# A change to a kernel

A Trainium2 kernel in raw Bass. Each change is traced through the code before it is run; then its result is given, and at the end why.

## The inputs

From the reference program:

~~~python
D_MODEL = 1024
BATCH = 1
SEQ = 256
DEPTH = 1
MEM_LEN = 256
D_CONV = D_MODEL
CONV_KERNEL = 31
D_SHORT = D_MODEL
SHORT_KERNEL = 3
D_POOL = D_MODEL
POOL_WINDOWS = (2, 4, 8, 16)
N_POOL_GROUPS = 4
POOL_GROUP = D_POOL // N_POOL_GROUPS
N_BRANCHES = 3
D_IN_PROJ = 2 * D_CONV + 3 * D_SHORT + D_POOL + N_BRANCHES * D_MODEL
N_XHEADS = 4
XHEAD_DIM = D_MODEL // N_XHEADS
N_EXPERTS = 32
TOP_K = 4
D_EXPERT = D_MODEL
SWIGLU_LIMIT = 7.0
SWIGLU_ALPHA = 1.702
EXPERT_BLOCK = 128
DEEPNORM_ALPHA = float((2 * DEPTH) ** 0.25)
DEEPNORM_BETA = float((8 * DEPTH) ** -0.25)
LN_EPS = 1e-5
DEPTH_2 = 2
HEAD_DIM = 64
N_SB_HEADS = 8
N_MOBA_HEADS = 8
N_ATT_HEADS = N_SB_HEADS + N_MOBA_HEADS
ATT_W = N_ATT_HEADS * HEAD_DIM
SB_QBLOCK = 128
MOBA_BLOCK = 256
MOBA_TOPK = 3
MOBA_QBLOCK = 32
N_RET_HEADS = 4
RET_DK = D_MODEL // N_RET_HEADS
RET_DV = 2 * RET_DK
RET_QK_W = N_RET_HEADS * RET_DK
RET_V_W = N_RET_HEADS * RET_DV
RET_CHUNK = 128
D_FF = -(-8 * D_MODEL // 768) * 256
def setup_inputs(seed=0):
    out = dict(first_inputs(seed))
    for name, value in second_inputs(seed + 1).items():
        if name != "x":
            out[name + "_2"] = value
    return out
def setup_inputs(seed=0):
    import zlib
    import numpy as np
    out = dict(_drawn_inputs(seed))
    spreads = {}
    factors = {'mem_ln_g': 4.962,
     'mem_ln_b': 2.891,
     'ln_a_b': 4.214,
     'b_a_out': 3.791,
     'b_gu': 8.0,
     'b_down': 8.0,
     'ret_gn_2': 2.883}
    for name, (base, spread) in spreads.items():
        noise = np.random.default_rng([zlib.crc32(name.encode()), seed]).standard_normal(out[name].shape)
        drawn = base * np.exp(spread * noise) if base else spread * noise
        out[name] = __import__('jax').numpy.asarray(drawn.astype(out[name].dtype))
    for name, factor in factors.items():
        out[name] = (out[name] * factor).astype(out[name].dtype)
    return out
~~~

## The kernel

This version passes the check below. Parts that the changes do not touch are left out, as marked.

~~~python
from contextlib import ExitStack
import concourse.bass as bass
import numpy as np
from concourse import mybir
F32 = mybir.dt.float32
F32R = mybir.dt.float32r
I32 = mybir.dt.int32
U32 = mybir.dt.uint32
ALU = mybir.AluOpType
ACT = mybir.ActivationFunctionType
AX_X = mybir.AxisListType.X
P = 128
D = 1024
T = 256
DC = D // P
TT = T // P
# ... lines 17 to 21 left out
BANKS = 4
TAPS_A, TAPS_B = 31, 3
WINDOWS = (2, 4, 8, 16)
XHEADS, XD = 4, 256
# ... lines 26 to 32 left out
FF = 2816
FC = FF // P
HD = 64
RH, RV = 4, 512
# ... lines 37 to 40 left out
PCOL, NPARAM = {}, 0
# ... lines 42 to 47 left out
C1, NC1, C2, NC2 = {}, 0, {}, 0
# ... lines 49 to 62 left out
class Plan:
    def __init__(self):
        self.tiles = []
        self.units = []
        self.groups = 0
        self.products = 0
        self.done = {}
# ... lines 70 to 82 left out
    def block(self, parts, rows=D, token=False):
        b = Block()
        b.kc = rows // P
        b.groups = [self.groups, self.groups + 1]
        self.groups += 2
        b.units = []
        for k0 in range(0, rows, D):
            k1 = min(k0 + D, rows)
            cut, at = [], 0
            for w, c0, n in parts:
                cut.append((w[k0:k1, c0:c0 + n], at, (k1 - k0) // P))
                at += n
            t = self.tile(cut)
            for j in range(2):
                u = Unit()
                u.n, u.tile, u.j, u.token = len(self.units), t, j, token
                u.kc = (k1 - k0) // P // (2 if token else 1)
                u.k_in = j * u.kc if token else 0
                u.k0 = k0 // P + u.k_in
                self.products += 2 if token else 1
                u.done = self.products
                self.units.append(u)
                b.units.append(u)
            t.freed = [("mm_done", self.products)]
        for j, g in enumerate(b.groups):
            last = b.units[-1] if token else b.units[-2 + j]
            self.done[g], self.unit_of[g] = last.done - (1 - j if token else 0), last.n
        return b
    def turn(self):
        b = Block()
        b.groups = [self.groups + q for q in range(4)]
# ... lines 114 to 118 left out
def build_program(nc, a, consts1, consts2, decay, params, rows, out):
    with ExitStack() as ctx:
        def sb(name, shape, dt=F32):
            return ctx.enter_context(nc.sbuf_tensor(name, shape, dt))
        sems = {}
        def sem(name):
            if name not in sems:
                sems[name] = ctx.enter_context(nc.semaphore(name))
            return sems[name]
        bank = [ctx.enter_context(nc.psum_tensor(f"bank{i}", [P, 512], F32)) for i in range(4)]
        pair = [ctx.enter_context(nc.psum_tensor(f"pair{i}", [P, 1024], F32)) for i in range(2)]
# ... lines 130 to 141 left out
        arena = sb("arena", [P, 9 * DC * T])
        arena_at = nc.sbuf_base - 9 * DC * T * 4
        arena_r = alias("arena_r", [P, 9 * DC * T], arena_at)
        a_pad = sb("a_pad", [P, DC, T + TAPS_A - 1])
        cv_pad = sb("cv_pad", [P, DC, T + TAPS_B - 1])
        par = sb("par", [P, NPARAM])
# ... lines 148 to 154 stand in the diff
        silu_c = sb("silu_c", [P, DC + 32])
        rows4 = sb("rows4", [P, 1])
        mod = sb("mod", [P, 96])
        gscale = sb("gscale", [P, 4 * DC])
# ... lines 159 to 161 left out
        def split_big(i, chunks=DC, at=0):
            o = i * DC * T + at
            return arena_r[:, o:o + chunks * T].rearrange("p (c t) -> p c t", c=chunks)
        def pc(name, i=0, n=1):
            return par[:, PCOL[name] + i:PCOL[name] + i + n]
        def k1(name, n=P):
            return c1[:, C1[name]:C1[name] + n]
        ident = k1("ident")
# ... lines 170 to 186 left out
        plan = Plan()
        w_in = a["w_in"][0]
        O_SIG, O_GB, O_GC, O_V, O_POOL, O_G = D, 2 * D, 3 * D, 4 * D, 5 * D, 6 * D
# ... lines 190 to 214 left out
            pool_tile.freed = [("mm_done", plan.products)]
# ... lines 216 to 245 left out
        N1, PRODUCTS1, UNITS1 = len(plan.tiles), plan.products, len(plan.units)
        qkv_w, ret_w = a["att_w_qkv_2"][0], a["ret_w_in_2"][0]
        turn_h = [plan.turn()]
        aq, ak, av, ada_group = [], [], [], {}
# ... lines 250 to 255 stand in the diff
        aq.append(plan.block([(qkv_w, 0, 512)]))
        ak.append(plan.block([(qkv_w, D, 512)]))
        av.append(plan.block([(qkv_w, 2 * D, 512)], token=True))
        plan_ada()
        aq.append(plan.block([(qkv_w, 512, 512)]))
# ... lines 261 to 283 left out
        def plan_feed_forward(layer):
            w = a["ffn_w_gate_up_2"][layer]
            turn_h.append(plan.turn())
            gate_up.append([])
            for i in range(FC // 2):
                gate_up[layer].append(plan.block([(w, 256 * i, 256), (w, FF + 256 * i, 256)]))
            down.append([plan.block([(a["ffn_w_down_2"][layer], 512 * i, 512)], rows=FF, token=True) for i in range(2)])
        plan_feed_forward(0)
        turn_h.append(plan.turn())
# ... lines 293 to 299 stand in the diff
        loaded = [sem(f"loaded{i}") for i in range(RING)]
        evac = [sem(f"evacuated{i}") for i in range(BANKS)]
        mloaded = [sem(f"expert_loaded{i}") for i in range(ERING)]
        m_tile = [sem(f"expert_taken{i}") for i in range(ERING)]
# ... lines 304 to 324 left out
        def wait_evac(eng, g):
            eng.wait_ge(evac[g % BANKS], g // BANKS + 1)
        def wait_evac_all(eng, blocks):
            gs = [g for b in blocks for g in b.groups]
            for g in gs[-BANKS:]:
                wait_evac(eng, g)
# ... lines 331 to 334 left out
        def cut(o, n):
            return arena[:, o:o + n]
# ... lines 337 to 356 left out
        negm, den, rden, cmax, over = (cut(r1 + 352 + 2 * k, 2) for k in range(5))
        MAXIT = T // CAP * NEXP
        pos_of, gate_of = (cut(r1 + 384 + 256 * k, 2 * MAXIT).rearrange("p (i e) -> p i e", i=2) for k in range(2))
        idx = sb("idx", [P, 2, 8], U32)
        nrounds = sb("nrounds", [P, 2], I32)
# ... lines 362 to 368 stand in the diff
        prob = [cut(scratch + 512 * h, 512) for h in range(XHEADS)]
        pT = [cut(DC * T + 512 * h, 512) for h in range(XHEADS)]
        xmax, xneg, xsum, xrec = (small[:, 8 * k:8 * k + 8] for k in range(4))
        bmax, bneg, bsum = ([small[:, 32 + 8 * j + 4 * k:36 + 8 * j + 4 * k] for k in range(2)] for j in range(3))
        stats = small[:, 0:24].rearrange("p (i b s) -> p i b s", i=TT, b=2)
        moments, rms2 = small[:, 24:28].rearrange("p (i m) -> p i m", i=TT), small[:, 28:30]
        inv, warm = small[:, 30:32], small[:, 63:64]
        NSB = 8
        attn2, q2, kk2 = big(1), big(3), big(4)
# ... lines 378 to 395 stand in the diff
            return ada_bank(i)[:, 0:4] if i >= 12 else bank[7][:, 4 * i:4 * i + 4]
        rows_1, rows_2, rows_3 = (arena[:, k * DC * T:(k + 1) * DC * T] for k in (6, 4, 8))
        row_end = cut(17408, D)
        gate_row, gate_diag = cut(2 * DC * T, D), cut(2 * DC * T + D, D)
        gated = [cut(DC * T + 512 * i, 512) for i in range(2)]
# ... lines 401 to 407 left out
        splits = {}
        def split(name, src, high, low):
            splits[name] = (len(splits) + 1, src, high, low)
            return high, low, 2 * len(splits)
        sx = split("x", xT, x_high[:, :, :], x_low[:, :, :])
        s_gb = split("gate_b", gate_b, split_big(5), split_big(4))
        s_mem = split("mem", memT, split_big(1), split_big(5))
        s_conv = split("conv", conv, split_big(3), split_big(2))
        s_m = split("mix", m_sum, split_big(2), split_big(7))
        s_x1 = split("x1", x1T, x_high[:, :, :], x_low[:, :, :])
        s_attn = split("attn", attn, x_high[:, :, :], x_low[:, :, :])
# ... lines 419 to 425 stand in the diff
            return slice(0, n), slice(n, 2 * n)
        def units_of(*blocks):
            return [u.n for b in blocks for u in b.units]
# ... lines 429 to 448 left out
        block = ctx.enter_context(nc.Block())
        @block.sync
        def _(sp):
            sp.dma_start(xT[:, 0:4, :], a["xT"][0:512, :].rearrange("(c p) t -> p c t", p=P)).then_inc(sem("x_in"), 16)
            sp.dma_start(xT[:, 4:8, :], a["xT"][512:D, :].rearrange("(c p) t -> p c t", p=P)).then_inc(sem("x_in"), 16)
            def load_tile(t):
                if t.n >= RING and not N1 <= t.n < N1 + RING:
                    for name, value in plan.tiles[t.n - RING].freed:
                        sp.wait_ge(sem(name), value)
# ... lines 458 to 465 left out
            sp.dma_start(par[:, :], params).then_inc(sem("par_in"), 16)
            for t in plan.tiles[1:4]:
                load_tile(t)
            sp.dma_start(mem_tok, a["mem"].rearrange("(i p) f -> p i f", p=P)).then_inc(sem("mem_in"), 16)
            sp.dma_start(x_tok, a["x"].rearrange("(i p) f -> p i f", p=P)).then_inc(sem("x_tok_in"), 16)
            sp.dma_start(c1[:, :], consts1).then_inc(sem("c1_in"), 16)
            for t in plan.tiles[4:N1]:
                if t.n == xv[1].units[0].tile.n:
                    sp.wait_ge(sem("mixed"), 12)
                    sp.dma_start(rows_1, rows[:, 0:2 * D]).then_inc(sem("rows_in"), 16)
                if t.n == xo[1].units[0].tile.n:
                    sp.wait_ge(sem("x_scores"), XHEADS)
                    sp.dma_start(rows_2, rows[:, 2 * D:4 * D]).then_inc(sem("rows_in"), 16)
                load_tile(t)
            def gu_tile(e, k):
                src = a["w_gu"][0][e, 2 * P * k:2 * P * (k + 1), :]
                sp.dma_start(gu_ring[k], src.rearrange("(k p) n -> p k n", p=P)).then_inc(mloaded[k], 16)
            def down_tile(e, k):
                src = a["w_down"][0][e, 4 * P * k:4 * P * (k + 1), :]
                sp.dma_start(down_ring[k], src.rearrange("(k p) n -> p k n", p=P)).then_inc(mloaded[4 + k], 16)
            final = {n % RING: n for n in range(N1)}
            for k in sorted(final, key=final.get) + list(range(RING, ERING)):
                if final.get(k) == xo[0].units[0].tile.n:
                    sp.wait_ge(sem("x_split"), s_attn[2])
                    sp.dma_start(rw, a["router_w"][0].rearrange("(k p) e -> p k e", p=P)).then_inc(sem("router_in"), 16)
                    sp.dma_start(bdown[0:NEXP, :], a["b_down"][0]).then_inc(sem("router_in"), 16)
                if k < RING:
                    for name, value in plan.tiles[final[k]].freed:
                        sp.wait_ge(sem(name), value)
                else:
                    sp.wait_ge(sem("mm_done"), PRODUCTS1)
# ... lines 497 to 500 left out
            sp.wait_ge(sem("h_tok"), 2)
            sp.dma_start(rows_3, rows[:, 4 * D:6 * D]).then_inc(sem("rows_in"), 16)
            sp.dma_start(c2[:, 0:NC2], consts2).then_inc(sem("c2_in"), 16)
            sp.dma_start(dec, decay.rearrange("p (h t) -> p h t", h=RH)).then_inc(sem("c2_in"), 16)
            sp.wait_ge(sem("rounds_ready"), 1)
            n = sp.value_load(nrounds[0:1, 0:1], min_val=1, max_val=T // CAP)
            for k in range(RING):
                sp.wait_ge(m_tile[k], 1)
                gu_tile(1, k)
            rest = sp.value_load(nrounds[0:1, 1:2], min_val=NEXP - 2, max_val=T // CAP * NEXP - 2)
            with sp.Fori(0, rest) as e:
                for k in range(RING):
                    sp.wait_ge(m_tile[k], e + 2)
                    gu_tile((e + 2) % NEXP, k)
                for k in range(2):
                    sp.wait_ge(m_tile[RING + k], e + 1)
                    down_tile((e + 1) % NEXP, k)
            for k in range(2):
                sp.wait_ge(m_tile[RING + k], rest + 1)
                down_tile(NEXP - 1, k)
            for t in plan.tiles[N1:]:
# ... lines 522 to 528 stand in the diff
                sp.wait_ge(sem("out_ready"), i + 1)
                sp.dma_start(out[i * P:(i + 1) * P, :], out_tok[:, i, :]).then_inc(sem("out_stored"), 16)
            sp.wait_ge(sem("out_stored"), 16 * TT)
        @block.tensor
        def _(pe):
            def open_group(g):
                if g >= BANKS:
                    pe.wait_ge(evac[g % BANKS], g // BANKS)
                return bank[g % BANKS]
            def arrived(t):
                pe.wait_ge(loaded[t.slot], t.loaded)
            def split_ready(name):
                pe.wait_ge(sem("x_split"), 2 * splits[name][0] - 1)
            def feature(b, x, units=(0, 1, 2, 3, 4, 5)):
                for u in [b.units[i] for i in units if i < len(b.units)]:
                    g = b.groups[u.j]
                    acc_bank = open_group(g) if u.k0 == 0 else bank[g % BANKS]
                    pe.wait_ge(sem("w_low"), u.n + 1)
                    high, low = high_part(u), low_part(u)
                    for ch in range(2):
                        for k in range(u.kc):
                            kk = u.k0 + k
                            if ch == 0 and u.j == 0 and kk == b.kc // 2 and x[2]:
                                pe.wait_ge(sem("x_split"), x[2])
                            for n, (w, xs) in enumerate(((high, x[0]), (high, x[1]), (low, x[0]))):
                                mm = pe.matmul(acc_bank[:, ch * T:(ch + 1) * T], w[:, k, ch * P:(ch + 1) * P],
# ... lines 555 to 561 stand in the diff
                        acc_bank = open_group(g) if u.k0 == 0 else bank[g % BANKS]
                        if i == 0:
                            pe.wait_ge(sem("w_low"), u.n + 1)
                        for k in range(u.kc):
# ... lines 566 to 573 stand in the diff
                        mm.then_inc(sem("mm_done"), 1)
            def turn(t):
                for i in range(TT):
                    pe.wait_ge(sem("tok_ready"), TT * t.n + i + 1)
                    for q, g in enumerate(t.block.groups):
# ... lines 579 to 583 left out
                        if i == TT - 1:
                            mm.then_inc(sem("mm_done"), 1)
# ... lines 586 to 616 left out
            pe.wait_ge(sem("consts_set"), 3)
# ... lines 618 to 635 left out
                    mm.then_inc(sem("mm_done"), 1)
# ... lines 637 to 730 left out
            pe.wait_ge(sem("mod_ready"), 1)
# ... lines 732 to 827 left out
            def causal_out(dst, v_cols, probs, n_rows=P):
                pe.matmul(dst[:, 0:T], v_cols(0), probs[:, 0:T], start=True, stop=False)
                return pe.matmul(dst[:, P:T], v_cols(1), probs[:, T:T + P], start=False, stop=True)
# ... lines 831 to 974 left out
            def feed_forward(layer):
                turn(t_h[2 * layer + 1])
                split_ready(("h1", "h3")[layer])
                for i, b in enumerate(gate_up[layer]):
                    feature(b, s_h[2 * layer + 1])
# ... lines 980 to 1036 stand in the diff
            steps = [0]
            def link(ins):
                steps[0] += 1
                ins.then_inc(sem("act_step"), 1)
                act.wait_ge(sem("act_step"), steps[0])
            highs = [0]
            def high_until(n):
                while highs[0] <= n:
                    u = plan.units[highs[0]]
                    act.wait_ge(loaded[u.tile.slot], u.tile.loaded)
                    if u.n >= HIGHS:
                        act.wait_ge(sem("mm_done"), plan.units[u.n - HIGHS].done)
                    nc.scalar.activation(high_part(u), raw_part(u), ACT.Copy).then_inc(sem("w_high"), 1)
                    highs[0] += 1
            def split_high(name, turned=None, which=(0, 1)):
                n, src, high, _ = splits[name]
                if n > 1:
                    act.wait_ge(sem("x_split"), 2 * (n - 1))
                for i in which:
                    c = halves(src)[i]
                    if turned:
# ... lines 1058 to 1065 stand in the diff
                    high_until(ahead(g))
                act.wait_ge(sem("mm_done"), plan.done[g])
            def group(g, op):
                complete(g)
                for ch in range(2):
                    ins = op(ch, bank[g % BANKS][:, ch * T:(ch + 1) * T])
                ins.then_inc(evac[g % BANKS], 1)
            def copy_group(g, dst):
                complete(g)
                nc.scalar.activation(dst, bank[g % BANKS][:, :], ACT.Copy).then_inc(evac[g % BANKS], 1)
            stds = [0]
            def roots(eps_col, centre=True):
                for i in range(TT):
                    stds[0] += 1
                    act.wait_ge(sem("spread"), stds[0])
                    nc.scalar.activation(inv[:, i:i + 1], moments[:, i, 1:2] if centre else rms2[:, i:i + 1], ACT.Sqrt,
                                         bias=eps[:, eps_col:eps_col + 1]).then_inc(sem("std"), 1)
# ... lines 1083 to 1088 left out
            def gate_row_in(n):
                for o in range(2):
                    act.wait_ge(sem("gate_mm"), 2 * n + o + 1)
                    nc.scalar.activation(gate_row[:, 512 * o:512 * (o + 1)], bank[4 + o][:, :],
                                         ACT.Copy).then_inc(sem("gate_row"), 1)
# ... lines 1094 to 1097 left out
            def copy_tokens(blocks, dst):
                for i, b in enumerate(blocks):
                    for j, g in enumerate(b.groups):
                        copy_group(g, dst[:, j, 512 * i:512 * i + 512])
            def norm_square(n, blocks=None):
                if n.c:
                    act.wait_ge(sem("ln_cen"), n.c)
                for i, c in enumerate(halves(n.src)):
                    if blocks:
                        wait_evac_all(act, blocks[i:i + 1])
                    nc.scalar.activation(n.sq[:, c, :], n.src[:, c, :], ACT.Square).then_inc(sem("ln_sq"), 1)
            def norm_std(n):
# ... lines 1110 to 1112 left out
                nc.scalar.activation(rstd[:, :], bank[5][:, 0:T], ACT.Sqrt, bias=n.eps).then_inc(sem("ln_std"), 1)
            def ada_take(i):
# ... lines 1115 to 1117 left out
                nc.scalar.activation(ada_acc[i % 2], ada_bank(i)[:, :], ACT.Copy).then_inc(sem("ada_taken"), 1)
            act.wait_ge(sem("consts_set"), 3)
# ... lines 1120 to 1142 left out
            for i, b in enumerate(pi):
                for j, g in enumerate(b.groups):
                    group(g, lambda ch, ps: nc.scalar.activation(
                        pool_in[:, 4 * i + 2 * j + ch, PADW:], ps, ACT.Identity,
                        bias=pc("b_in", O_POOL // P + 4 * i + 2 * j + ch)))
            for i, b in enumerate(gb):
                for j, g in enumerate(b.groups):
                    group(g, lambda ch, ps: nc.scalar.activation(
                        gate_b[:, 4 * i + 2 * j + ch, :], ps, ACT.Identity,
                        bias=pc("b_in", O_GB // P + 4 * i + 2 * j + ch)))
            high_until(units_of(branch_gate["c", 0])[1])
            act.wait_ge(sem("pooled_ready"), len(WINDOWS))
            def branch_gates(name, k, i, off, dst):
                for j, g in enumerate(branch_gate[name, i].groups):
# ... lines 1157 to 1159 left out
                    group(g, lambda ch, ps: nc.scalar.activation(
                        dst[n % len(dst)][:, ch * T:(ch + 1) * T], ps, ACT.Sigmoid,
                        bias=pc("b_in", (O_G + off) // P + 4 * i + 2 * j + ch)))
# ... lines 1163 to 1224 left out
            for h in range(XHEADS):
                act.wait_ge(sem("x_max"), h + 1)
                for i in range(TT):
                    ins = nc.scalar.activation(half(prob[h])[:, i, :], bank[h][:, i * T:(i + 1) * T], ACT.Exp,
                                               bias=xneg[:, 2 * h + i:2 * h + i + 1], scale=XD ** -0.5,
# ... lines 1230 to 1310 left out
                        act.wait_ge(sem("ff_hidden"), m - 1)
# ... lines 1312 to 1410 left out
            high_until(units_of(rq[0])[1])
            ready_roots()
            roots(1, False)
            turn_out(t_h[2])
# ... lines 1415 to 1443 stand in the diff
            high_until(len(plan.units) - 1)
            ready_roots()
            roots(1, False)
        @block.vector
        def _(dve):
            steps = [0]
            def link(ins):
                steps[0] += 1
                ins.then_inc(sem("dve_step"), 1)
                dve.wait_ge(sem("dve_step"), steps[0])
            V = nc.vector
            lows = [0]
            def low_until(n):
                while lows[0] <= n:
                    u = plan.units[lows[0]]
                    dve.wait_ge(sem("w_high"), u.n + 1)
                    V.tensor_tensor(low_part(u), raw_part(u), high_part(u).bitcast(F32), ALU.subtract).then_inc(sem("w_low"), 1)
                    lows[0] += 1
            def split_low(name, which=(0, 1)):
                n, src, high, low = splits[name]
                for i in which:
                    c = halves(src)[i]
                    dve.wait_ge(sem("x_high"), 2 * n - 1 + i)
                    V.tensor_tensor(low[:, c, :], src[:, c, :], high[:, c, :].bitcast(F32),
                                    ALU.subtract).then_inc(sem("x_split"), 1)
            def bcast(b, n):
                return b.rearrange("p (o t) -> p o t", o=1).to_broadcast([P, n, T])
            def norm_centre(n):
                dve.wait_ge(sem("ln_mean"), n.c)
                V.tensor_tensor(n.src, n.src, bcast(bank[4][:, 0:T], DC), ALU.subtract).then_inc(sem("ln_cen"), 1)
# ... lines 1474 to 1491 left out
            def conv_until(n):
                while taps[0] < n:
                    m = taps[0]
                    pair, tap, c = m // (2 * TAPS_A), m % (2 * TAPS_A) // 2, 2 * (m // (2 * TAPS_A)) + m % 2
                    if tap == 0:
                        wait_evac(dve, glu[pair].groups[1])
# ... lines 1498 to 1517 left out
            def measure(i, b, src):
                V.bn_stats(stats[:, i, b, :], src[:, i, 512 * b:512 * (b + 1)]).then_inc(sem("measured"), 1)
# ... lines 1520 to 1546 left out
            def turn_out(t):
                for q in (2, 3):
                    g = t.block.groups[q]
                    dve.wait_ge(sem("mm_done"), plan.done[g])
# ... lines 1551 to 1554 left out
                    ins.then_inc(evac[g % BANKS], 1)
            def add_tokens(blocks, op, then):
                for o, b in enumerate(blocks):
                    for i, g in enumerate(b.groups):
                        low_until(ahead(g))
                        dve.wait_ge(sem("mm_done"), plan.done[g])
                        op(x_tok[:, i, 512 * o:512 * (o + 1)], bank[g % BANKS][:, :], o).then_inc(evac[g % BANKS], 1)
# ... lines 1562 to 1565 left out
            def affine(i, src, row, dst, scale=None):
                sl = src[:, i, :]
                g, b = row[:, 0:D], row[:, D:2 * D]
                if scale is None:
                    link(V.tensor_tensor(dst[:, i, :], sl, g, ALU.mult))
                    return V.tensor_tensor(dst[:, i, :], dst[:, i, :], b, ALU.add)
                link(V.scalar_tensor_tensor(out=dst[:, i, :], in0=sl, scalar=scale, in1=g, op0=ALU.mult, op1=ALU.mult))
# ... lines 1573 to 1580 stand in the diff
            V.memset(silu_c[:, :], 0.0).then_inc(sem("silu_zero"), 1)
            split_low("x")
            dve.wait_ge(sem("par_in"), 16)
            for i, b in enumerate(glu):
# ... lines 1585 to 1587 left out
                dve.wait_ge(sem("mm_done"), plan.done[g])
# ... lines 1589 to 1593 left out
                ins.then_inc(evac[g % BANKS], 1)
# ... lines 1595 to 1602 left out
            V.tensor_reduce(rows4[:, :], ident[:, 0:P:32], AX_X, ALU.add).then_inc(sem("rows4"), 1)
# ... lines 1604 to 1665 left out
                ins.then_inc(sem("mod_ready"), 1)
# ... lines 1667 to 1751 left out
            def activate(it, b):
# ... lines 1753 to 1756 left out
                bias = par[:, bass.ds(e * 16 + (PCOL["b_gu"] + 8 * b), 8)].rearrange(
# ... lines 1758 to 1813 left out
            dve.wait_ge(sem("mod_ready"), 1)
# ... lines 1815 to 1909 left out
            soft_scale(3)
            for i in range(18, 21):
                ada_in(i)
            split_low("attn2", (1,))
# ... lines 1914 to 1920 stand in the diff
                    ins = V.tensor_scalar(gate_diag[:, c * P:(c + 1) * P], ident, mcol(layer, j)(c), None, ALU.mult)
                    if c % 4 == 3:
                        ins.then_inc(sem("gate_diag"), 1)
# ... lines 1924 to 1930 left out
            def feed_forward(layer):
# ... lines 1932 to 1935 left out
                for i, b in enumerate(gate_up[layer]):
# ... lines 1937 to 1939 left out
                    dve.wait_ge(sem("mm_done"), plan.done[g])
                    V.tensor_tensor(ff_h[i % 2], bank[g % BANKS][:, :], ff_s[i % 2],
                                    ALU.mult).then_inc(evac[g % BANKS], 1)
# ... lines 1943 to 1945 left out
                    V.tensor_tensor(low, half(ff_h[i % 2]), high.bitcast(F32),
                                    ALU.subtract).then_inc(sem("ff_hidden"), 1)
# ... lines 1948 to 1966 left out
            for n_, (X, blocks) in enumerate(((q2, rq), (kk2, rk))):
# ... lines 1968 to 1971 left out
                cos, sin = bcast(k2("ret_cos", T), RH), bcast(k2("ret_sin", T), RH)
                link(V.tensor_tensor(rot_t[0], x2, sin, ALU.mult))
                link(V.tensor_tensor(rot_t[1], x1, sin, ALU.mult))
                link(V.tensor_tensor(x1, x1, cos, ALU.mult))
                link(V.tensor_tensor(x2, x2, cos, ALU.mult))
# ... lines 1977 to 2014 stand in the diff
        def _(pool):
            steps = [0]
            def link(ins):
                steps[0] += 1
                ins.then_inc(sem("pool_step"), 1)
                pool.wait_ge(sem("pool_step"), steps[0])
            G = nc.gpsimd
            G.memset(a_pad[:, :, 0:TAPS_A - 1], 0.0).then_inc(sem("pads_zero"), 1)
            G.memset(cv_pad[:, :, 0:TAPS_B - 1], 0.0).then_inc(sem("pads_zero"), 1)
# ... lines 2024 to 2032 left out
            for k, w in enumerate(WINDOWS):
# ... lines 2034 to 2044 left out
                G.tensor_tensor(pooled[:, 2 * k:2 * k + 2, :], pooled[:, 2 * k:2 * k + 2, :], u[:, :, PADW:],
                                ALU.subtract).then_inc(sem("pooled_ready"), 1)
# ... lines 2047 to 2071 left out
def _constants():
# ... lines 2073 to 2084 left out
    ret, rope = angles(XD, i), angles(HD, i % (HD // 2))
# ... lines 2086 to 2125 left out
~~~

## The check

Each version is built for the chip and then run in the instruction-level simulator with its race detector on. The run must end, and the outputs must be finite and agree with the reference within bounds. A version can fail by a data race, a semaphore race, a deadlock, NaN or inf, wrong values, a read of memory that it has not written, or a refusal by the build. The simulator fills memory that was never written with NaN and refuses most reads of bytes that still belong to an earlier tile.

## Change 1, to the kernel above

~~~diff
--- before.py
+++ after.py
@@ -148,7 +148,6 @@
         c1 = sb("c1", [P, NC1])
         ones = sb("ones", [P, P])
         mean_w = sb("mean_w", [P, P])
-        mean_v = sb("mean_v", [P, P])
         eps = sb("eps", [P, 3])
         rstd = sb("rstd", [P, T])
         small = sb("small", [P, 64])
@@ -250,6 +249,12 @@
         def plan_groups(n):
             plan.groups += n
             return [plan.groups - n + k for k in range(n)]
+        def plan_products(n):
+            gs = plan_groups(n)
+            for g in gs:
+                plan.products += 1
+                plan.done[g] = plan.products
+            return gs
         def plan_ada():
             ada_group[len(ada)] = plan_groups(1)[0]
             ada_tiles(1)
@@ -293,7 +298,10 @@
         rq = [plan.block([(ret_w, 512 * i, 512)]) for i in range(2)]
         rk = [plan.block([(ret_w, D + 512 * i, 512)]) for i in range(2)]
         rv = [plan.block([(ret_w, 2 * D + 512 * i, 512)], token=True) for i in range(4)]
-        rg = [plan.block([(ret_w, 4 * D + 512 * i, 512)]) for i in range(4)]
+        rg, ret_turn = [], []
+        for i in range(RH):
+            rg.append(plan.block([(ret_w, 4 * D + 512 * i, 512)]))
+            ret_turn.append(plan_products(2))
         ro = [plan.block([(a["ret_w_o_2"][0], 512 * i, 512)], rows=2 * D, token=True) for i in range(2)]
         plan_feed_forward(1)
         plan.stop()
@@ -362,7 +370,7 @@
         c2 = a_pad[:, :, :].rearrange("p c t -> p (c t)")
         soft_t = [c2[:, NC2:NC2 + 768].rearrange("p (h n) -> p h n", h=2),
                   cv_pad[:, :, :].rearrange("p c t -> p (c t)")[:, RH * T:RH * T + 768].rearrange("p (h n) -> p h n", h=2)]
-        att_a = [c2[:, NC2 + 384 * i:NC2 + 384 * (i + 1)] for i in range(2)]
+        inner = [t[:, j, :] for t in soft_t for j in range(2)]
         dec = cv_pad[:, :, :].rearrange("p c t -> p (c t)")[:, 0:RH * T].rearrange("p (h t) -> p h t", h=RH)
         def k2(name, n=P):
             return c2[:, C2[name]:C2[name] + n]
@@ -378,18 +386,19 @@
         v2 = big(5).rearrange("p c t -> p (c t)").rearrange("p (i f) -> p i f", i=TT)
         v2r = cut(5 * DC * T, 2 * DC * T).rearrange("p (i f) -> p i f", i=TT)
         hidden = (split_big(3, FC), split_big(3, FC, FC * T), None)
-        ret_split = (split_big(3, 16), split_big(3, 16, FC * T))
+        ret_split = (split_big(3, 16), split_big(5, 16), None)
         def pairs(o, n):
             return [cut(o + 768 * k, 768).rearrange("p (h n) -> p h n", h=2) for k in range(n)]
         a_z, a_e, soft = pairs(6 * DC * T, 4), pairs(6 * DC * T + 3072, 4), pairs(2 * DC * T, 2)
         rope_t = cut(2 * DC * T + 1536, 512)
         ff_s = [cut(DC * T + 512 * i, 512) for i in range(2)]
         ff_h = [cut(DC * T + 1024 + 512 * i, 512) for i in range(2)]
-        ret_o = cut(DC * T, 2 * DC * T).rearrange("p (c t) -> p c t", c=16)
+        ret_x = cut(DC * T, 2 * DC * T).rearrange("p (i f) -> p i f", i=TT)
         ret_g = cut(7 * DC * T, 2 * DC * T).rearrange("p (c t) -> p c t", c=16)
-        ret_sq = cut(3 * DC * T, 2 * DC * T).rearrange("p (c t) -> p c t", c=16)
         rot_t = [cut(DC * T + 1024 * i, 1024).rearrange("p (h t) -> p h t", h=RH) for i in range(2)]
-        gn_std = cv_pad[:, :, :].rearrange("p c t -> p (c t)")[:, RH * T:2 * RH * T].rearrange("p (h t) -> p h t", h=RH)
+        gn_stats = rstd[:, 0:48].rearrange("p (h i s) -> p h i s", h=RH, i=TT)
+        gn_moments = rstd[:, 48:64].rearrange("p (h i m) -> p h i m", h=RH, i=TT)
+        gn_inv, gn_shift = (rstd[:, 64 + 8 * k:72 + 8 * k].rearrange("p (h i) -> p h i", h=RH) for k in range(2))
         def ada_bank(i):
             return bank[6] if i < 12 else bank[ada_group[i] % BANKS]
         def ada_cols(i):
@@ -419,7 +428,6 @@
         s_h = [split("h0", big(2), x_high[:, :, :], x_low[:, :, :])]
         s_attn2 = split("attn2", attn2, x_high[:, :, :], x_low[:, :, :])
         s_h += [split("h1", big(2), x_high[:, :, :], x_low[:, :, :]), split("h2", big(2), x_high[:, :, :], x_low[:, :, :])]
-        s_ret = split("ret", ret_o, *ret_split)
         s_h.append(split("h3", big(2), x_high[:, :, :], x_low[:, :, :]))
         def halves(x):
             n = x.shape[1] // 2
@@ -522,7 +530,7 @@
                 if t.n < N1 + RING:
                     sp.wait_ge(m_tile[t.slot], n * NEXP)
                 if t.n == down[1][0].units[0].tile.n:
-                    sp.wait_ge(sem("gn_out"), 2)
+                    sp.wait_ge(sem("ret_split"), RH)
                     sp.dma_start(row_end, rows[:, 6 * D:7 * D]).then_inc(sem("rows_in"), 16)
                 load_tile(t)
             for i in range(TT):
@@ -555,7 +563,7 @@
                                                xs[:, kk, :], start=kk + ch + n == 0, stop=kk == b.kc - 1 and n == 2,
                                                skip_group_check=True)
                     mm.then_inc(sem("mm_done"), 1)
-            def token(b, x, hidden_of=None, units=(0, 1, 2, 3, 4, 5)):
+            def token(b, x, ready=None, units=(0, 1, 2, 3, 4, 5)):
                 for u in [b.units[i] for i in units if i < len(b.units)]:
                     high, low = high_part(u), low_part(u)
                     for i, g in enumerate(b.groups):
@@ -566,8 +574,9 @@
                             kk = u.k0 + k
                             if i == 0 and kk == b.kc // 2 and x[2]:
                                 pe.wait_ge(sem("x_split"), x[2])
-                            if i == 0 and hidden_of is not None:
-                                pe.wait_ge(sem("ff_hidden"), hidden_of + kk // 2 + 1)
+                            if i == 0 and ready is not None:
+                                name, before, chunks = ready
+                                pe.wait_ge(sem(name), before + kk // chunks + 1)
                             for n, (xs, w) in enumerate(((x[0], high), (x[0], low), (x[1], high))):
                                 mm = pe.matmul(acc_bank[:, :], xs[:, kk, i * P:(i + 1) * P], w[:, k, :],
                                                start=kk + n == 0, stop=kk == b.kc - 1 and n == 2)
@@ -980,57 +989,59 @@
                     if i == 0:
                         gate_rows(2 * layer + 1)
                 for b in down[layer]:
-                    token(b, hidden, layer * (FC // 2))
+                    token(b, hidden, ("ff_hidden", layer * (FC // 2), 2))
             feed_forward(0)
             turn(t_h[2])
             split_ready("h2")
             for b in rq + rk:
                 feature(b, s_h[2])
-            for b in rv:
-                token(b, s_h[2])
-            for b in rg:
-                feature(b, s_h[2])
-            pe.wait_ge(sem("mod_ready"), 2)
+            def ret_scores(h):
+                for k in range(2):
+                    pe.matmul(bank[4 + h][:, 0:T], kk2[:, 2 * h + k, 0:P], q2[:, 2 * h + k, :], start=k == 0, stop=k == 1)
+                for k in range(2):
+                    mm = pe.matmul(bank[4 + h][:, T:T + P], kk2[:, 2 * h + k, P:T], q2[:, 2 * h + k, P:T], start=k == 0,
+                                   stop=k == 1)
+                mm.then_inc(sem("ret_s"), 1)
+            def ret_out(h):
+                pe.wait_ge(sem("ret_inner"), (2, 4, 3, 4)[h])
+                wait_evac_all(pe, rv[h:h + 1])
+                if h >= 2:
+                    pe.wait_ge(sem("gn_x"), h - 1)
+                o = [bank[4 + 2 * (h % 2) + i][:, :] for i in range(TT)]
+                v0, v1 = (v2r[:, i, RV * h:RV * (h + 1)] for i in range(TT))
+                pe.matmul(o[0], inner[h][:, 0:P], v0, start=True, stop=True)
+                pe.matmul(o[1], inner[h][:, P:T], v0, start=True, stop=False)
+                pe.matmul(o[1], inner[h][:, T:T + P], v1, start=False, stop=True).then_inc(sem("ret_omm"), 1)
+            def ret_turned(h):
+                pe.wait_ge(sem("gn_x"), h + 1)
+                for q, g in enumerate(ret_turn[h]):
+                    dst = open_group(g)
+                    for ch in range(2):
+                        for i in range(TT):
+                            f = RV * h + P * (2 * q + ch)
+                            mm = pe.transpose(dst[:, ch * T + i * P:ch * T + (i + 1) * P], ret_x[:, i, f:f + P], ident)
+                    mm.then_inc(sem("mm_done"), 1)
+            token(rv[0], s_h[2])
+            token(rv[1], s_h[2])
             pe.wait_ge(sem("ret_rot"), 2)
-            wait_evac_all(pe, rv + rg)
-            for i in range(RH + 1):
-                if i < RH:
-                    b = bank[4 + i % 2]
-                    if i >= 2:
-                        pe.wait_ge(sem("ret_inner"), i - 1)
-                    for k in range(2):
-                        pe.matmul(b[:, 0:T], kk2[:, 2 * i + k, 0:P], q2[:, 2 * i + k, :], start=k == 0, stop=k == 1)
-                    for k in range(2):
-                        mm = pe.matmul(b[:, T:T + P], kk2[:, 2 * i + k, P:T], q2[:, 2 * i + k, P:T], start=k == 0,
-                                       stop=k == 1)
-                    mm.then_inc(sem("ret_s"), 1)
-                if i >= 1:
-                    h = i - 1
-                    pe.wait_ge(sem("ret_inner"), h + 1)
-                    for cp in range(2):
-                        n_ = 2 * h + cp
-                        if n_ >= 2:
-                            pe.wait_ge(sem("ret_o"), n_ - 1)
-                        for ch in range(2):
-                            f = RV * h + P * (2 * cp + ch)
-                            mm = causal_out(bank[6 + n_ % 2][:, ch * T:(ch + 1) * T],
-                                            lambda j: v2r[:, j, f:f + P], att_a[h % 2])
-                        mm.then_inc(sem("ret_omm"), 1)
-            pe.wait_ge(sem("ret_o"), 2 * RH)
-            for src, done, need in ((ret_o, "gn_mean", None), (ret_sq, "gn_var", "gn_sq")):
-                for h in range(RH):
-                    b = bank[(4 if done == "gn_mean" else 6) + h // 2]
-                    if need:
-                        pe.wait_ge(sem(need), h + 1)
-                    for c in range(4):
-                        mm = pe.matmul(b[:, (h % 2) * T:(h % 2 + 1) * T], mean_v[:, :], src[:, 4 * h + c, :],
-                                       start=c == 0, stop=c == 3)
-                    if h % 2:
-                        mm.then_inc(sem(done), 1)
-            split_ready("ret")
+            for h in range(RH):
+                ret_scores(h)
+            token(rv[2], s_h[2])
+            ret_out(0)
+            token(rv[3], s_h[2], units=(0,))
+            ret_out(1)
+            token(rv[3], s_h[2], units=(1,))
+            ret_out(2)
+            feature(rg[0], s_h[2], units=(0,))
+            ret_out(3)
+            feature(rg[0], s_h[2], units=(1,))
+            ret_turned(0)
+            for h in range(1, RH):
+                feature(rg[h], s_h[2])
+                ret_turned(h)
+            token(ro[0], ret_split, ("ret_split", 0, 4))
             gate_rows(2)
-            for b in ro:
-                token(b, s_ret)
+            token(ro[1], ret_split, ("ret_split", 0, 4))
             feed_forward(1)
         @block.scalar
         def _(act):
@@ -1058,8 +1069,6 @@
                         act.wait_ge(sem("mm_done"), plan.done[turned.groups[3]])
                         wait_evac(act, turned.groups[2 * i])
                         wait_evac(act, turned.groups[2 * i + 1])
-                    if name == "ret":
-                        act.wait_ge(sem("gn_out"), i + 1)
                     nc.scalar.activation(high[:, c, :], src[:, c, :], ACT.Copy).then_inc(sem("x_high"), 1)
             def complete(g):
                 if g in plan.unit_of:
@@ -1415,29 +1424,49 @@
             split_high("h2", turn_h[2])
             copy_features(rq, q2)
             copy_features(rk, kk2)
-            copy_tokens(rv, v2r)
-            for i, b in enumerate(rg):
-                for j, g in enumerate(b.groups):
-                    complete(g)
-                    c = 4 * i + 2 * j
-                    nc.scalar.activation(ret_g[:, c:c + 2, :].rearrange("p c t -> p (c t)"), bank[g % BANKS][:, :],
-                                         ACT.Silu).then_inc(evac[g % BANKS], 1)
+            def gn_root(h):
+                act.wait_ge(sem("gn_spread"), h + 1)
+                nc.scalar.activation(gn_inv[:, h, :], gn_moments[:, h, :, 1], ACT.Sqrt,
+                                     bias=eps[:, 2:3]).then_inc(sem("gn_std"), 1)
+            def gn_normalise(h):
+                act.wait_ge(sem("gn_inv"), h + 1)
+                for i in range(TT):
+                    ins = nc.scalar.activation(ret_x[:, i, RV * h:RV * (h + 1)], bank[4 + 2 * (h % 2) + i][:, :],
+                                               ACT.Identity, scale=gn_inv[:, h, i:i + 1], bias=gn_shift[:, h, i:i + 1])
+                ins.then_inc(sem("gn_x"), 1)
+            def ret_silu(h, j):
+                g, c = rg[h].groups[j], 4 * h + 2 * j
+                complete(g)
+                nc.scalar.activation(ret_g[:, c:c + 2, :].rearrange("p c t -> p (c t)"), bank[g % BANKS][:, :],
+                                     ACT.Silu).then_inc(evac[g % BANKS], 1)
+            def ret_high(h):
+                act.wait_ge(sem("ret_gated"), h + 1)
+                nc.scalar.activation(ret_split[0][:, 4 * h:4 * h + 4, :], ret_g[:, 4 * h:4 * h + 4, :],
+                                     ACT.Copy).then_inc(sem("ret_high"), 1)
+            for i in range(3):
+                for j, g in enumerate(rv[i].groups):
+                    copy_group(g, v2r[:, j, RV * i:RV * (i + 1)])
+            gn_root(0)
+            high_until(units_of(rg[0])[0])
+            gn_normalise(0)
+            for j, g in enumerate(rv[3].groups):
+                copy_group(g, v2r[:, j, RV * 3:RV * 4])
+            gn_root(1)
+            gn_normalise(1)
+            gn_root(2)
+            high_until(units_of(rg[1])[0])
+            gn_normalise(2)
+            ret_silu(0, 0)
+            gn_root(3)
+            high_until(units_of(rg[1])[1])
+            gn_normalise(3)
+            ret_silu(0, 1)
+            ret_high(0)
+            for h in range(1, RH):
+                for j in range(2):
+                    ret_silu(h, j)
+                ret_high(h)
             high_until(units_of(ro[0])[1])
-            for n_ in range(2 * RH):
-                act.wait_ge(sem("ret_omm"), n_ + 1)
-                if n_ == 0:
-                    act.wait_ge(sem("ret_rot"), 2)
-                nc.scalar.activation(ret_o[:, 2 * n_:2 * n_ + 2, :].rearrange("p c t -> p (c t)"),
-                                     bank[6 + n_ % 2][:, :], ACT.Copy).then_inc(sem("ret_o"), 1)
-            for h in range(RH):
-                act.wait_ge(sem("gn_cen"), h + 1)
-                nc.scalar.activation(ret_sq[:, 4 * h:4 * h + 4, :], ret_o[:, 4 * h:4 * h + 4, :],
-                                     ACT.Square).then_inc(sem("gn_sq"), 1)
-            for hp in range(2):
-                act.wait_ge(sem("gn_var"), hp + 1)
-                nc.scalar.activation(gn_std[:, 2 * hp:2 * hp + 2, :].rearrange("p c t -> p (c t)"), bank[6 + hp][:, :],
-                                     ACT.Sqrt, bias=eps[:, 2:3]).then_inc(sem("gn_std"), 1)
-            split_high("ret")
             gate_row_in(2)
             high_until(units_of(gate_up[1][0])[1])
             feed_forward(1)
@@ -1573,8 +1602,7 @@
                 return V.scalar_tensor_tensor(out=dst[:, i, :], in0=b, scalar=scale, in1=dst[:, i, :], op0=ALU.mult,
                                               op1=ALU.add)
             V.memset(ones[:, :], 1.0).then_inc(sem("consts_set"), 1)
-            V.memset(mean_w[:, :], 1.0 / D)
-            V.memset(mean_v[:, :], 1.0 / RV).then_inc(sem("consts_set"), 1)
+            V.memset(mean_w[:, :], 1.0 / D).then_inc(sem("consts_set"), 1)
             V.memset(eps[:, 0:1], LN_EPS)
             V.memset(eps[:, 1:2], RMS_EPS)
             V.memset(eps[:, 2:3], GN_EPS).then_inc(sem("consts_set"), 1)
@@ -1914,7 +1942,8 @@
             for i in range(21, 24):
                 ada_in(i)
             def gate_diags(n, layer, j, name):
-                dve.wait_ge(sem("x_split"), 2 * splits[name][0])
+                if name:
+                    dve.wait_ge(sem("x_split"), 2 * splits[name][0])
                 if n:
                     dve.wait_ge(sem("gate_mm"), 2 * n)
                 for c in range(DC):
@@ -1977,38 +2006,50 @@
                 link(V.tensor_tensor(x1, x1, rot_t[0], ALU.subtract))
                 V.tensor_tensor(x2, x2, rot_t[1], ALU.add).then_inc(sem("ret_rot"), 1)
                 dve.wait_ge(sem("ret_rot"), n_ + 1)
-            low_until(units_of(ro[0])[1])
+            low_until(units_of(rv[2])[1])
+            def gn_measure(h):
+                dve.wait_ge(sem("ret_omm"), h + 1)
+                for i in range(TT):
+                    ins = V.bn_stats(gn_stats[:, h, i, :], bank[4 + 2 * (h % 2) + i][:, :])
+                link(ins)
+                for i in range(TT):
+                    ins = V.bn_aggr(gn_moments[:, h, i, :], gn_stats[:, h, i, :])
+                ins.then_inc(sem("gn_spread"), 1)
+            def gn_invert(h):
+                dve.wait_ge(sem("gn_std"), h + 1)
+                link(V.reciprocal(gn_inv[:, h, :], gn_inv[:, h, :]))
+                dve.wait_ge(sem("gn_spread"), h + 1)
+                V.scalar_tensor_tensor(out=gn_shift[:, h, :], in0=gn_moments[:, h, :, 0], scalar=-1.0,
+                                       in1=gn_inv[:, h, :], op0=ALU.mult, op1=ALU.mult).then_inc(sem("gn_inv"), 1)
             for h in range(RH):
-                k = h % 2
                 dve.wait_ge(sem("ret_s"), h + 1)
-                if h >= 2:
-                    dve.wait_ge(sem("ret_omm"), 2 * (h - 1))
-                V.tensor_tensor(att_a[k][:, 0:T], bank[4 + k][:, 0:T], dec[:, h, :], ALU.mult)
-                V.tensor_tensor(att_a[k][:, T:T + P], bank[4 + k][:, T:T + P], dec[:, h, 0:P],
+                V.tensor_tensor(inner[h][:, 0:T], bank[4 + h][:, 0:T], dec[:, h, :], ALU.mult)
+                V.tensor_tensor(inner[h][:, T:T + P], bank[4 + h][:, T:T + P], dec[:, h, 0:P],
                                 ALU.mult).then_inc(sem("ret_inner"), 1)
+            low_until(units_of(rv[3])[1])
+            for h, n in enumerate(units_of(rg[0], rg[1])):
+                gn_measure(h)
+                low_until(n)
+                gn_invert(h)
             for h in range(RH):
-                dve.wait_ge(sem("gn_mean"), h // 2 + 1)
-                oh = ret_o[:, 4 * h:4 * h + 4, :]
-                V.tensor_tensor(oh, oh, bcast(bank[4 + h // 2][:, (h % 2) * T:(h % 2 + 1) * T], 4),
-                                ALU.subtract).then_inc(sem("gn_cen"), 1)
-            dve.wait_ge(sem("gn_cen"), RH)
-            for hp in range(2):
-                dve.wait_ge(sem("gn_std"), hp + 1)
-                pair = gn_std[:, 2 * hp:2 * hp + 2, :]
-                link(V.reciprocal(pair, pair))
-                for h in (2 * hp, 2 * hp + 1):
-                    oh = ret_o[:, 4 * h:4 * h + 4, :]
-                    ins = V.tensor_tensor(oh, oh, bcast(gn_std[:, h, :], 4), ALU.mult)
-                link(ins)
-                if hp:
-                    split_low("ret", (0,))
-                for c in range(8 * hp, 8 * hp + 8):
-                    ins = V.scalar_tensor_tensor(out=ret_o[:, c, :], in0=ret_o[:, c, :], scalar=pc("ret_gn_2", c),
-                                                 in1=ret_g[:, c, :], op0=ALU.mult, op1=ALU.mult)
-                ins.then_inc(sem("gn_out"), 1)
-            dve.wait_ge(sem("gn_out"), 2)
-            split_low("ret", (1,))
-            gate_diags(2, 1, 2, "ret")
+                low_until(units_of(rg[h + 1] if h + 1 < RH else ro[0])[1])
+                for q, g in enumerate(ret_turn[h]):
+                    wait_evac(dve, rg[h].groups[q])
+                    dve.wait_ge(sem("mm_done"), plan.done[g])
+                    for ch in range(2):
+                        c = 4 * h + 2 * q + ch
+                        ins = V.scalar_tensor_tensor(out=ret_g[:, c, :], in0=bank[g % BANKS][:, ch * T:(ch + 1) * T],
+                                                     scalar=pc("ret_gn_2", c), in1=ret_g[:, c, :], op0=ALU.mult,
+                                                     op1=ALU.mult)
+                    ins.then_inc(evac[g % BANKS], 1)
+                for g in ret_turn[h]:
+                    wait_evac(dve, g)
+                dve.sem_inc(sem("ret_gated"), 1)
+                dve.wait_ge(sem("ret_high"), h + 1)
+                heads = slice(4 * h, 4 * h + 4)
+                V.tensor_tensor(ret_split[1][:, heads, :], ret_g[:, heads, :], ret_split[0][:, heads, :].bitcast(F32),
+                                ALU.subtract).then_inc(sem("ret_split"), 1)
+            gate_diags(2, 1, 2, None)
             add_gated(2, ro, lambda i: spread_normalise(t_h[3], i, False))
             feed_forward(1)
         @block.gpsimd
~~~

### Trace

1. Hunks in diff order.
- `mean_v` removed.
- `plan_products` added; it numbers groups and products.
- `rg` interleaved with `ret_turn`, two groups per head.
- `att_a` becomes `inner[0..3]` over `soft_t`.
- `ret_split` low moves to `split_big(5, 16)`; `ret_x` takes arena parts 1 and 2; `gn_*` live in `rstd[:, 0:80]`; `s_ret` is gone.
- SP waits `ret_split` 4 before `row_end`.
- `token` takes `ready`.
- PE retention is rewritten: scores in banks 4 to 7, then outputs, transposes, `ro[0]`, `gate_rows(2)`, `ro[1]`.
- ACT: new `gn_root`, `gn_normalise`, `ret_silu`, `ret_high`.
- DVE: new constants chain, `gate_diags` with `None`, `gn_measure`, `gn_invert`, gating from PSUM.

2. Constants. `consts_set` still gets 3: `ones`, `mean_w`, `eps[:, 2:3]`. The waits for 3 hold.

3. Product numbers. Is `mm_done` issued in planned order? The plan has rv3, rg0, turn0, rg1, turn1 and so on. PE issues rv3 unit 0, unit 1, rg0 unit 0, unit 1, `ret_turned(0)`, then `feature(rg[h])`, `ret_turned(h)`. `token` adds 2 per unit and `ret_turned` adds 2. The orders agree.

4. Score and output banks. `ret_out(0)` overwrites banks 4 and 5, holding scores 0 and 1, after `ret_inner` 2. `ret_out(1)` overwrites 6 and 7 after 4. `ret_out(2)` waits `gn_x` 1 and `ret_out(3)` waits `gn_x` 2, so the normalising read of the same banks is finished, and that read follows the statistics through `gn_spread`, `gn_std`, `gn_inv`. `gate_rows(2)` returns to banks 4 and 5 after `ret_turned(2)` waited `gn_x` 3. These close.

5. Memory. `inner[2]`, `inner[3]` end at 1024 + 768 = 1792 of 2064 words in `cv_pad`. `gn_stats` needs 4 * 2 * 6 = 48 words, moments 16, inverse and shift 8 each: 80 of 256. Low halves occupy parts 5 and 6, where `v2r` lives; the first low write follows turn0's `mm_done`, behind `ret_out(3)` on PE, and the Trainium skill's TensorE page says matmuls complete in program order. High halves overwrite `q2` and `kk2`, last read before `ret_s` 4. `gate_diag` overlaps `ret_x[:, 1, 1024:2048]`; DVE writes it after turn3's `mm_done`. `row_end` starts at 17408, inside `ret_g` chunks 12 to 15; `ret_split` 4 follows both readers. No unordered pair appears.

6. `dve.sem_inc(sem("ret_gated"), 1)` stands behind `wait_evac(dve, g)` for both groups of the head, and those increments ride on the gating writes. It is a true completion signal.

7. Weight pipeline through the statistics. Call rv0's units 0 and 1; then rv3 is 6, 7; rg0 8, 9; rg1 10, 11; rg3 14, 15; ro0 16 to 19. DVE does `low_until` 7 before `gn_measure(0)`, while ACT has only copied rv2 before `gn_root(0)`. Does w_high reach unit 7? `complete` of rv2 runs `high_until(ahead(g))` with unit 5. The body of `ahead` is left out; a lead of two units gives 7. Then `high_until` 8 precedes normalise 0, copying rv3 gives 9, explicit calls give 10 and 11, matching DVE's lows 8, 9, 10, 11. This stretch runs with a lead of two, and the explicit calls for 8, 10 and 11 only have a purpose if the lead is about that.

8. Later heads. `ret_silu(1, 0)` and `(1, 1)` give 12 and 13; DVE needs 13 for h=1. Turn1 opens banks evacuated by DVE for turn0. At h=3 DVE needs `low_until(units_of(ro[0])[1])` = 17, and `ret_silu(3, 1)` gives 15 + 2 = 17. `ret_high(3)` and `ret_split` 4 follow. No cycle so far.

9. The `ro` blocks. `plan.block(..., rows=2 * D, token=True)` loops k0 over 0 and 1024, two units each, so `ro[0]` has four units: 16, 17, 18, 19. PE now runs `token(ro[0], ret_split, ("ret_split", 0, 4))` over all four, waiting `w_low` for u.n + 1 at each. Only then comes `gate_rows(2)`, then `ro[1]`. Before the change `gate_rows(2)` came ahead of both.

10. ACT at that place: `ret_high(3)`, `high_until(units_of(ro[0])[1])`, which is unit 17, then `gate_row_in(2)`. The latter waits `gate_mm` >= 2 * 2 + 0 + 1 = 5. The feed-forward pass left 4, since DVE itself waits `gate_mm` 4 in `gate_diags(2, ...)`. The fifth must come from PE's `gate_rows(2)`, after `token(ro[0])`.

11. Who supplies highs 18 and 19? On ACT the next `high_until` stands after `gate_row_in(2)`. DVE's `add_gated(2, ro, ...)` may call `low_until(ahead(g))`, but every low waits `w_high` of its unit. So PE unit 18 waits for `w_low` 18, DVE for `w_high` 18, ACT for `gate_mm` 5, and PE for unit 18.

12. Could an earlier `ahead` have reached 19? That needs a lead of four from unit 15 in `ret_silu(3, 1)`, before its evacuation. `high_until` 19 needs `mm_done` of unit 19 - HIGHS. Unit 16 cannot be done then, since `ro[0]` opens the banks of rg3's groups, the second not yet evacuated. So HIGHS would have to be at least 4. The defining line is left out, but four highs and four lows of 8 KiB each are 64 KiB; the arena (72 KiB), four 16 KiB raw tiles (64) and pads (17) already take 153 of about 208 KiB. Such a ring does not fit unless it shares memory. The calls `high_until(units_of(rg[0])[0])` and `high_until(units_of(ro[0])[1])` would also be idle with a lead of four.

13. Weighing. The memory and bank reuse, riskiest being the low halves over `v2r`, is ordered. The moved `gate_rows(2)` forms a cycle of PE, DVE and ACT on every schedule, given the two-unit lead the code implies. The forecast is a hang in `token(ro[0])` at its third unit; the remaining doubt is the unseen `ahead` and HIGHS.

Verdict before the run: it deadlocks (chance of passing: 10 in 100).

### Result

The version deadlocked.

~~~text
DeadlockException: Deadlock detected!
simulate(): machine quiescent with 11 timeline(s) still parked — deadlock:
  Core 0: ACT waits for PE, PE waits for DVE, DVE waits for ACT.
  The program has branches, so an instruction said to be still to come may never run.
  Core 0: ACT is stuck at I-10562 (Activation, kernel.py:1101): gate_mm (Sem192) is 4 and must be >= 5. PE I-7830 (Matmult, kernel.py:598) would add 1, but comes 50 instructions after I-7772, where PE is stuck; 3 more instructions would add to it.
  Core 0: PE is stuck at I-7772 (EventSemaphore, just before kernel.py:581): w_low (Sem139) is 140 and must be >= 141. DVE I-12762 (TensorTensor, kernel.py:1489) would add 1, but DVE is stuck at it; 39 more instructions would add to it.
  Core 0: DVE is stuck at I-12762 (TensorTensor, kernel.py:1489): w_high (Sem200) is 140 and must be >= 141. ACT I-10567 (Activation, kernel.py:1060) would add 1, but comes 3 instructions after I-10562, where ACT is stuck; 39 more instructions would add to
~~~

## Trying a fix

Steps 10 and 11 found this cycle: ACT wants `gate_mm` 5, PE wants `w_low` 141 for unit 2 of `ro[0]`, DVE wants `w_high` 141. The repair must issue `gate_rows(2)` after unit 1, the last one copied before `gate_row_in(2)`.

~~~diff
--- before.py
+++ after.py
@@ -1040,6 +1040,7 @@
                 feature(rg[h], s_h[2])
                 ret_turned(h)
-            token(ro[0], ret_split, ("ret_split", 0, 4))
+            token(ro[0], ret_split, ("ret_split", 0, 4), units=(0, 1))
             gate_rows(2)
+            token(ro[0], ret_split, ("ret_split", 0, 4), units=(2, 3))
             token(ro[1], ret_split, ("ret_split", 0, 4))
             feed_forward(1)
~~~

The run already passed units 0 and 1, and `gate_diags(2, ...)` needs no later product, so `gate_mm` reaches 5 and 6 and ACT goes on to copy units 2 and 3. The `mm_done` order is unchanged; the open accumulation lies outside banks 4 and 5. Left to doubt are the unseen bodies of `gate_rows` and `add_gated`, and a race or wrong values that the hang kept hidden. Chance of passing: 84 in 100.

The patched version passed the check.

The pass confirms that raising the handshake after unit 1 of `ro[0]` ends the cycle; the patched version was not run on a chip. The "must" in the statement of the repair is too strong: the code also allows `gate_rows(2)` ahead of all of `ro[0]`, as before the change. The patch keeps the retention rewrite and gives up part of the moved order: units 2 and 3 now stand behind `gate_rows(2)`. The left-out bodies of `gate_rows` and `add_gated` remain unseen.

## Why change 1 failed

Engines that wait on each other in a ring never resume, so each operand has to be prepared before its preparer waits for a signal that its consumer raises later. Before the change `gate_rows(2)` preceded both `ro` blocks on PE, so a short lead of highs sufficed.

A chip would hang too (not run): these are semaphore waits in the program itself, and the Trainium skill's page on debugging hangs names an unsatisfiable set of waits as a cause of hangs.

The trace in hindsight. Steps 9 to 11 decided it. Unit 18, counted from `rv[0]` as in step 7, is unit 140 of the message.

Step 7 rested on a guess about the left-out `ahead`; step 12 on the unseen HIGHS and on memory it could not fully add up. By step 8's count the call for unit 17 is idle with a lead of two as well, so that call is no evidence against a lead of four. Step 11 did not depend on the left-out `add_gated`: whatever it calls, every low waits for `w_high` of its unit.

The failing run settles the main doubt: nothing had run ahead to the third unit when ACT blocked. The pass of the patched version shows that the hang hid no second fault that this check reports.

To carry over. When a block of matrix work is moved ahead of a handshake on one engine, count all its units, including those of a second tile, and check that the engine preparing its operands issues every one of them before it waits for that handshake.
